# A change to a kernel

A Trainium2 kernel in raw Bass. Each change is traced through the code before it is run; then its result is given, and at the end why.

## The inputs

From the reference program:

~~~python
D_MODEL = 1024
BATCH = 1
SEQ = 512
DEPTH = 1
CONV_CH = D_MODEL
CONV_WIDTH = 31
HEAD_DIM = 64
N_Q_HEADS = D_MODEL // HEAD_DIM
N_KV_HEADS = N_Q_HEADS // 8
GROUP = N_Q_HEADS // N_KV_HEADS
WINDOW = 128
ROT_DIM = HEAD_DIM // 4
ROPE_THETA = 500000.0
W_CONV_COLS = 2 * CONV_CH
W_Q_COLS = N_Q_HEADS * HEAD_DIM
W_KV_COLS = N_KV_HEADS * HEAD_DIM
W_GATE_COLS = 2 * D_MODEL
IN_COLS = W_CONV_COLS + W_Q_COLS + 2 * W_KV_COLS + W_GATE_COLS
N_EXPERTS = 32
TOP_K = 4
D_EXPERT = D_MODEL
SWIGLU_LIMIT = 7.0
SWIGLU_ALPHA = 1.702
EXPERT_BLOCK = 128
RMS_EPS = 1e-5
LN_EPS = 1e-5
kernel_name = "hybrid_conformer_swa_sink_moe_block"
F32 = jnp.float32
_drawn_inputs = setup_inputs
def setup_inputs(seed: int = 0) -> dict:
    key = jax.random.key(seed)
    ks = jax.random.split(key, 20)
    L, D, C, E, F = DEPTH, D_MODEL, CONV_CH, N_EXPERTS, D_EXPERT
    nrm = lambda k, shape, fan: jax.random.normal(k, shape, F32) * (fan ** -0.5)
    x = jax.random.normal(ks[0], (BATCH, SEQ, D), F32)
    positions = jnp.broadcast_to(jnp.arange(SEQ, dtype=jnp.int32), (BATCH, SEQ))
    return {
        "x": x,
        "positions": positions,
        "g_mix_norm": 1.0 + 0.02 * jax.random.normal(ks[1], (L, D), F32),
        "w_in": nrm(ks[2], (L, D, IN_COLS), D),
        "w_dw": nrm(ks[3], (L, CONV_WIDTH, C), CONV_WIDTH),
        "b_dw": 0.01 * jax.random.normal(ks[4], (L, C), F32),
        "g_conv_ln": 1.0 + 0.02 * jax.random.normal(ks[5], (L, C), F32),
        "b_conv_ln": 0.01 * jax.random.normal(ks[6], (L, C), F32),
        "w_conv_out": nrm(ks[7], (L, C, D), C),
        "attn_sinks": 0.5 * jax.random.normal(ks[8], (L, N_Q_HEADS), F32),
        "w_attn_out": nrm(ks[9], (L, N_Q_HEADS * HEAD_DIM, D), N_Q_HEADS * HEAD_DIM),
        "w_out": nrm(ks[10], (L, D, D), D),
        "g_ffn_norm": 1.0 + 0.02 * jax.random.normal(ks[11], (L, D), F32),
        "w_router": nrm(ks[12], (L, D, E), D),
        "b_router": 0.01 * jax.random.normal(ks[13], (L, E), F32),
        "w_mlp1": nrm(ks[14], (L, E, D, 2 * F), D),
        "b_mlp1": 0.01 * jax.random.normal(ks[15], (L, E, 2 * F), F32),
        "w_mlp2": nrm(ks[16], (L, E, F, D), F),
        "b_mlp2": 0.01 * jax.random.normal(ks[17], (L, E, D), F32),
        "g_final": 1.0 + 0.02 * jax.random.normal(ks[18], (D,), F32),
    }
def setup_inputs(seed=0):
    import zlib
    import numpy as np
    out = dict(_drawn_inputs(seed))
    spreads = {}
    factors = {'b_conv_ln': 2.803, 'attn_sinks': 5.901, 'b_mlp1': 8.0, 'b_mlp2': 8.0, 'g_final': 2.906}
    for name, (base, spread) in spreads.items():
        noise = np.random.default_rng([zlib.crc32(name.encode()), seed]).standard_normal(out[name].shape)
        drawn = base * np.exp(spread * noise) if base else spread * noise
        out[name] = __import__('jax').numpy.asarray(drawn.astype(out[name].dtype))
    for name, factor in factors.items():
        out[name] = (out[name] * factor).astype(out[name].dtype)
    return out
~~~

## The kernel

This version passes the check below. Parts that the changes do not touch are left out, as marked.

~~~python
from contextlib import ExitStack
import numpy as np
import concourse.bass as bass
from concourse import mybir
F32 = mybir.dt.float32
BF16 = mybir.dt.bfloat16
I32 = mybir.dt.int32
ALU = mybir.AluOpType
ACT = mybir.ActivationFunctionType
AX = mybir.AxisListType
P = 128
D = 1024
SEQ = 512
TT = SEQ // P
KB = D // P
TAPS = 31
HALO = TAPS - 1
CW = SEQ + HALO
HEADS = 16
KV = 2
HD = 64
WIN = 128
SCALE = HD ** -0.5
EPS = 1e-5
E = 32
TOPK = 4
CAP = 96
G = 32
NG = CAP // G
FC = 256
LIMIT = 7.0
ALPHA = 1.702
MORE = (SEQ * TOPK) // CAP
NSLOT = 4
NU = 16
C_CONV, C_Q, C_KV, C_GATE, C_COUT, C_AOUT, C_WOUT, N_CHUNK = 0, 16, 24, 28, 44, 52, 60, 68
SKIP = 27
def used(n):
    return n + 1 if isinstance(n, int) and n < SKIP else n
def loads(n):
    return n // NSLOT + 1 - (n > SKIP and n % NSLOT == SKIP % NSLOT)
K_ID, K_MEAN, K_ONE, K_ROT, K_MASK = 0, 128, 256, 384, 512
K_FREQ = K_MASK + 512
K_HALFPI = K_FREQ + 1
K_PAD = K_HALFPI + 1
K_ROW = K_PAD + NG
K_P = K_ROW + NG
K_W = K_P + 1
B_TRI, B_ONE, B_SLOT = 0, 128, 256
HOT = NG * P + CAP
B_TOK = B_SLOT + HOT
B_W = B_TOK + TT * 3
V_DW, V_BDW, V_GLN, V_BLN, V_GMIX, V_BR = 0, 248, 256, 264, 272, 280
V_W = 281
TWO_PI = 2.0 * np.pi
PI_A = 6.28125
PI_B = float(np.floor((TWO_PI - PI_A) * 2**20) / 2**20)
PI_C = float(TWO_PI - PI_A - PI_B)
ROUND = 1.5 * 2.0**23
MASKED = -1e30
UNROUTED = 4096.0
class Tensors:
    pass
class Chain:
    def __init__(self, eng, sem):
        self.eng, self.sem, self.n = eng, sem, 0
    def add(self, ins):
        ins.then_inc(self.sem, 1)
        self.n += 1
    def sync(self, back=0, base=0):
        self.eng.wait_ge(self.sem, base + self.n - back)
    def link(self, ins, base=0):
        self.add(ins)
        self.sync(0, base)
def at(ap3, i):
    return ap3[:, bass.ds(i, 1), :].rearrange("p a n -> p (a n)")
def halves(ap, n):
    return ap.rearrange("p (a n) -> p a n", n=n)
def dense_half(nc, t):
    bank = t.bank
    ident = t.kf[:, K_ID:K_ID + P]
    eps = t.eps[:, 0:1]
    with nc.Block() as block:
        @block.sync
        def _(sp):
            sp.dma_start(t.kf[:, :], t.d_kf).then_inc(t.s_const, 16)
            for q in range(4):
                sp.dma_start(t.xT[:, 2 * q:2 * q + 2, :], t.d_xT[:, 2 * q:2 * q + 2, :]).then_inc(t.s_xT[q], 16)
            for s in range(NSLOT):
                sp.dma_start(t.wring[:, s, :], t.d_dense[s]).then_inc(t.s_w[s], 16)
            with sp.Fori(1, C_KV // NSLOT) as r:
                for s in range(NSLOT):
                    sp.wait_ge(t.s_prod, (r - 1) * NSLOT + s + 1)
                    sp.dma_start(t.wring[:, s, :], t.d_dense[bass.ds(r * NSLOT + s, 1)].rearrange("a p n -> (a p) n")).then_inc(t.s_w[s], 16)
            for n in range(C_KV, C_GATE + NSLOT):
                if n != SKIP:
                    if n - NSLOT != SKIP:
                        sp.wait_ge(t.s_prod, used(n - NSLOT))
                    sp.dma_start(t.wring[:, n % NSLOT, :], t.d_dense[n]).then_inc(t.s_w[n % NSLOT], 16)
            with sp.Fori(C_GATE // NSLOT + 1, N_CHUNK // NSLOT) as r:
                for s in range(NSLOT):
                    sp.wait_ge(t.s_prod, (r - 1) * NSLOT + s)
                    sp.dma_start(t.wring[:, s, :], t.d_dense[bass.ds(r * NSLOT + s, 1)].rearrange("a p n -> (a p) n")).then_inc(t.s_w[s], 16)
            sp.wait_ge(t.s_stat, 3)
            sp.wait_ge(t.s_ln, KB)
            sp.dma_start(t.h[:, :, :], t.d_x.rearrange("(a p) d -> p a d", p=P)).then_inc(t.s_x, 16)
            sp.wait_ge(t.s_merge, 2 * KB)
            for k in range(KB):
                sp.dma_start(t.w1[:, k, :], t.d_w1[0, k * P:(k + 1) * P, :]).then_inc(t.s_w1[k], 16)
            for j in range(4):
                sp.dma_start(t.w2[:, j, :, :], t.d_w2[0, j * FC:(j + 1) * FC, :].rearrange("(a p) n -> p a n", p=P)).then_inc(t.s_w2[j], 16)
            for j in range(TT):
                sp.wait_ge(t.s_u2, j + 1)
                sp.dma_start(t.d_u2[j * P:(j + 1) * P, :], t.u2[:, j, :]).then_inc(t.s_u2out, 16)
            sp.wait_ge(t.s_list, 1)
            sp.dma_start(t.d_list, t.listcol[:, :]).then_inc(t.s_listout, 16)
            sp.wait_ge(t.s_listout, 16)
            sp.dma_start(t.lists[:, :], t.d_list.rearrange("p c -> (p c)").unsqueeze(0)).then_inc(t.s_listin, 16)
            for j in range(TT):
                sp.wait_ge(t.s_acc, 2 * j + 2)
                sp.dma_start(t.d_acc[j * P:(j + 1) * P, :], t.h[:, j, :]).then_inc(t.s_accout, 16)
            sp.wait_ge(t.s_listin, 16)
            sp.wait_ge(t.s_u2out, 16 * TT)
            sp.wait_ge(t.s_accout, 16 * TT)
        @block.gpsimd
        def _(pool):
            pool.memset(t.cT[:, :, 0:HALO], 0.0).then_inc(t.s_zero, 1)
            pool.memset(t.kT[:, :, 0:WIN], 0.0).then_inc(t.s_zero, 1)
            pool.memset(t.v[:, 0, :], 0.0).then_inc(t.s_zero, 1)
            pool.wait_ge(t.s_rope, 2)
            pool.memset(t.zrow[:, :], 0.0).then_inc(t.s_zero, 1)
            pool.wait_ge(t.s_zero, 4)
            pool.dma_start(t.d_acc[SEQ:SEQ + P, :], t.zrow[:, :]).then_inc(t.s_scat, 48)
        @block.scalar
        def _(act):
# ... lines 136 to 150 left out
            with act.Fori(0, C_Q // NSLOT) as r:
                for s in range(2):
                    act.wait_ge(t.s_prod, r * 4 + s * 2 + 1)
                    act.activation(t.cT[:, bass.ds(r * 2 + s, 1), HALO:CW].rearrange("p a n -> p (a n)"), bank[2 * s][:, :], ACT.Copy).then_inc(t.s_evac, 1)
                    act.wait_ge(t.s_prod, r * 4 + s * 2 + 2)
                    act.activation(at(t.gates, r * 2 + s + KB), bank[2 * s + 1][:, :], ACT.Sigmoid).then_inc(t.s_evac, 1)
# ... lines 157 to 210 left out
        def _(pe):
            def product(out, s, rhs):
                for k in range(KB):
                    mm = pe.matmul(out, t.wring[:, s, k * P:(k + 1) * P], rhs[:, k, :], start=(k == 0), stop=(k == KB - 1))
                mm.then_inc(t.s_prod, 1)
# ... lines 216 to 240 left out
            for n in range(C_GATE, C_COUT):
                s = n % NSLOT
                pe.wait_ge(t.s_w[s], 16 * loads(n))
                pe.wait_ge(t.s_evac, n - 3 if n < C_GATE + 3 else n - NSLOT)
                product(bank[s][:, :], s, t.uT)
                i = n - C_GATE
# ... lines 247 to 359 left out
        def _(dve):
# ... lines 361 to 371 left out
            step.link(dve.tensor_scalar(t.ang[:, :], t.ang[:, :], 3.1415925, -3.1415925, ALU.min, ALU.max))
            dve.tensor_scalar(t.cos[:, :], t.ang[:, :], -1.0, None, ALU.mult).then_inc(t.s_ang, 1)
            dve.wait_ge(t.s_ang, 1)
            dve.tensor_tensor(t.cos[:, :], t.cos[:, :], t.ang[:, :], ALU.max).then_inc(t.s_ang, 1)
            dve.wait_ge(t.s_root, 1)
            step.link(dve.reciprocal(t.rstd[:, :], t.rstd[:, :]))
# ... lines 378 to 385 left out
                def tap(k):
                    return t.cT[:, bass.ds(i, 1), k:k + SEQ].rearrange("p a n -> p (a n)")
                def weight(k):
                    return t.chan[:, bass.ds(i * TAPS + V_DW + k, 1)]
# ... lines 390 to 412 left out
            for k in range(KB):
                dve.tensor_tensor(t.cv[:, k, :], t.cv[:, k, :], bank[6][:, :], ALU.subtract).then_inc(t.s_cent, 1)
            dve.wait_ge(t.s_cent, KB)
            dve.wait_ge(t.s_root, 2)
# ... lines 417 to 466 left out
            for j in range(TT):
                for c in range(2):
                    dve.tensor_tensor(t.h[:, j, c * SEQ:(c + 1) * SEQ], t.h[:, j, c * SEQ:(c + 1) * SEQ], bank[2 * j + c][:, :], ALU.add).then_inc(t.s_h, 1)
            dve.wait_ge(t.s_h, 2 * TT)
            dve.wait_ge(t.s_late, 32)
# ... lines 472 to 478 left out
            dve.wait_ge(t.s_route, 1)
            dve.tensor_scalar(t.lT[:, :], bank[4][:, 0:P], t.chan[:, V_BR:V_BR + 1], None, ALU.add).then_inc(t.s_lt, 1)
            dve.wait_ge(t.s_route, 2)
            step.link(dve.tensor_copy(t.logits[:, :, :], halves(bank[5][:, 0:P], E)))
            for j in range(TT):
                step.add(dve.max(t.top[:, j, :], t.logits[:, j, :]))
            step.sync()
            dve.tensor_scalar(t.nv1[:, :].unsqueeze(2), t.top[:, :, 0:1], -1.0, None, ALU.mult).then_inc(t.s_top, 1)
            v4 = t.top[:, :, TOPK - 1:TOPK].to_broadcast([P, TT, E])
            step.add(dve.tensor_tensor(t.sel[:, :, :], t.logits[:, :, :], v4, ALU.is_gt))
            step.link(dve.tensor_tensor(t.tie[:, :, :], t.logits[:, :, :], v4, ALU.is_equal))
            step.link(dve.tensor_reduce(t.room[:, :], t.sel[:, :, :], AX.X, ALU.add))
            step.link(dve.tensor_scalar(t.room[:, :], t.room[:, :], -1.0, float(TOPK), ALU.mult, ALU.add))
            for j in range(TT):
                step.add(dve.tensor_tensor_scan(t.rank[:, j, :], t.kf[:, K_ONE:K_ONE + E], t.tie[:, j, :], 0.0, ALU.mult, ALU.add))
# ... lines 494 to 499 left out
            step.link(dve.tensor_tensor(t.gate[:, :, :], t.gexp[:, :, :], t.sel[:, :, :], ALU.mult))
            step.link(dve.tensor_reduce(t.room[:, :], t.gate[:, :, :], AX.X, ALU.add))
            step.link(dve.reciprocal(t.room[:, :], t.room[:, :]))
            dve.tensor_tensor(t.gate[:, :, :], t.gate[:, :, :], t.room[:, :].unsqueeze(2).to_broadcast([P, TT, E]), ALU.mult).then_inc(t.s_gate, 1)
            dve.wait_ge(t.s_route, 4)
            step.link(dve.tensor_scalar(t.tie[:, :, :], t.sel[:, :, :], -UNROUTED, UNROUTED, ALU.mult, ALU.add))
            step.add(dve.tensor_tensor(t.place[:, :, :], halves(bank[6][:, 0:TT * E], E), t.tie[:, :, :], ALU.add))
            step.link(dve.tensor_copy(t.cnt[:, :], bank[7][:, 0:E]))
            step.link(dve.tensor_scalar(t.more[:, :], t.cnt[:, :], float(CAP), None, ALU.is_gt))
            for m in range(2, -(-SEQ // CAP)):
                step.link(dve.scalar_tensor_tensor(t.more[:, :], t.cnt[:, :], float(CAP * m), t.more[:, :], ALU.is_gt, ALU.add))
            step.link(dve.tensor_tensor_scan(t.run[:, :], t.kf[:, K_ONE:K_ONE + E], t.more[:, :], 0.0, ALU.mult, ALU.add))
            extra, own, before, isx = (t.tmp[:, c:c + 1] for c in range(4))
            pnum = t.kf[:, K_P:K_P + 1]
            step.link(dve.tensor_scalar(extra, pnum, float(E), None, ALU.subtract))
            step.add(dve.tensor_scalar(isx, pnum, float(E), None, ALU.is_ge))
            step.link(dve.tensor_scalar(t.below[:, :], t.run[:, :], extra, None, ALU.is_le))
            step.link(dve.tensor_reduce(own, t.below[:, :], AX.X, ALU.add))
            step.link(dve.tensor_tensor(t.below[:, :], t.below[:, :], t.more[:, :], ALU.mult))
            step.link(dve.tensor_reduce(before, t.below[:, :], AX.X, ALU.add))
            step.link(dve.tensor_scalar(own, own, float(E - 1), pnum, ALU.min, ALU.subtract))
            step.link(dve.tensor_tensor(own, own, isx, ALU.mult))
            step.add(dve.tensor_scalar(t.listcol[:, 0:1], own, pnum, None, ALU.add))
            step.link(dve.tensor_tensor(extra, extra, before, ALU.subtract))
            step.link(dve.tensor_scalar(extra, extra, 1.0, float(CAP), ALU.add, ALU.mult))
            step.link(dve.tensor_tensor(extra, extra, isx, ALU.mult))
            step.link(dve.tensor_scalar(t.listcol[:, 1:2], t.run[:, E - 1:E], float(E), None, ALU.add))
            dve.sem_inc(t.s_list, 1)
            dve.tensor_scalar(t.diag[:, :], ident, extra, None, ALU.mult).then_inc(t.s_diag, 1)
            for j in range(TT):
                step.add(dve.tensor_copy(t.bring[:, j, :, 0:3], t.kb[:, B_TOK + 3 * j:B_TOK + 3 * j + 3].unsqueeze(1).to_broadcast([P, E, 3])))
            dve.wait_ge(t.s_gate, 1)
            dve.wait_ge(t.s_route, 5)
            step.add(dve.tensor_copy(t.gT[:, :], bank[5][:, P:2 * P]))
            step.link(dve.tensor_copy(t.bring[:, :, :, 3], t.gate[:, :, :]))
            dve.sem_inc(t.s_gT, 1)
            step.link(dve.tensor_tensor(t.gate[:, :, :], t.gate[:, :, :], t.bring[:, :, :, 3], ALU.subtract))
            step.link(dve.tensor_copy(t.bring[:, :, :, 4], t.gate[:, :, :]))
            step.link(dve.tensor_tensor(t.gate[:, :, :], t.gate[:, :, :], t.bring[:, :, :, 4], ALU.subtract))
            step.link(dve.tensor_copy(t.bring[:, :, :, 5], t.gate[:, :, :]))
            for j in range(TT):
                for c in range(2):
                    dve.wait_ge(t.s_bias, 2 * j + c + 1)
                    dve.tensor_tensor(t.h[:, j, c * SEQ:(c + 1) * SEQ], t.h[:, j, c * SEQ:(c + 1) * SEQ], bank[2 * (j % 2) + c][:, :], ALU.add).then_inc(t.s_acc, 1)
            dve.wait_ge(t.s_first, 1)
            dve.tensor_copy(t.first[:, :], bank[4][:, 0:P]).then_inc(t.s_efirst, 1)
def mixture(nc, t):
    bank = t.bank
    ident = t.kf[:, K_ID:K_ID + P]
    PT, PX, PY = (5, 0, 1), (3, 4), (6, 7)
    with nc.Block() as block:
        def expert_of(eng, i):
            return eng.value_load(t.lists[0:1, bass.ds(i * 2, 1)], min_val=0, max_val=E - 1)
        def block_count(eng):
            return eng.value_load(t.lists[0:1, 1:2], min_val=E, max_val=E + MORE)
        @block.sync
        def _(sp):
            n = block_count(sp)
            with sp.Fori(0, n - 1) as i:
                e = expert_of(sp, i + 1)
                for k in range(KB):
                    sp.wait_ge(t.s_w1used, i * KB + k + 1)
                    sp.dma_start(t.w1[:, k, :], t.d_w1[bass.ds(e, 1), k * P:(k + 1) * P, :].rearrange("a p n -> (a p) n")).then_inc(t.s_w1[k], 16)
                for j in range(4):
                    sp.wait_ge(t.s_w2used, i * 4 + j + 1)
                    sp.dma_start(t.w2[:, j, :, :], t.d_w2[bass.ds(e, 1), j * FC:(j + 1) * FC, :].rearrange("e (a p) n -> p (e a) n", p=P)).then_inc(t.s_w2[j], 16)
        @block.gpsimd
        def _(pool):
            n = block_count(pool)
            def gather():
                pool.indirect_dma_start(out=t.xg[:, :], out_offset=None, in_=t.d_u2, in_offset=bass.IndirectOffsetOnAxis(ap=t.gidx[:, 0:1], axis=0)).then_inc(t.s_gather, 16)
            pool.wait_ge(t.s_gidx, 1)
            gather()
            with pool.Fori(0, n) as i:
                pool.wait_ge(t.s_gidx, i + 2)
                pool.wait_ge(t.s_xt, i * 2 + 2)
                pool.sem_inc(t.s_go, 1)
                gather()
                for g in range(NG):
                    pool.wait_ge(t.s_ysb, i * NG + g + 2)
                    pool.wait_ge(t.s_sidx, i + 1)
                    pool.sem_inc(t.s_go, 1)
                    pool.indirect_dma_start(out=t.d_acc4, out_offset=bass.IndirectOffsetOnAxis(ap=t.sidx[:, g:g + 1], axis=0), in_=t.ysb[:, g, :],
                                            in_offset=None, compute_op=ALU.add).then_inc(t.s_scat, 16)
            pool.wait_ge(t.s_gather, n * 16 + 16)
            pool.wait_ge(t.s_scat, n * 48 + 48)
        @block.scalar
        def _(act):
            n = block_count(act)
            def turn(i):
                act.wait_ge(t.s_xt, i * 2 + 1)
                act.activation(t.xe[:, 0:4, :], halves(bank[PX[0]][:, 0:4 * CAP], CAP), ACT.Copy).then_inc(t.s_xe, 1)
            act.dma_start(t.b1[:, :], t.d_b1[0]).then_inc(t.s_b1, 16)
            turn(0)
            with act.Fori(0, n) as i:
                for g in range(NG):
                    act.wait_ge(t.s_glu, i * NG + g + 1)
                    act.activation(t.sig[:, g, :], t.hb[:, g, 0:FC], ACT.Sigmoid, scale=ALPHA).then_inc(t.s_sig, 1)
                e = expert_of(act, i + 1)
                act.dma_start(t.b1[:, :], t.d_b1[bass.ds(e, 1)].rearrange("a p n -> (a p) n")).then_inc(t.s_b1, 16)
                turn(i + 1)
                act.wait_ge(t.s_scat, i * 48 + 48)
                for g in range(NG):
                    if g < NG - 1:
                        act.wait_ge(t.s_y, i * (NG - 1) + g + 1)
                    else:
                        act.wait_ge(t.s_w2used, i * 4 + 4)
                    act.activation(t.ysb[:, g, :], bank[PY[g % 2]][:, 0:FC], ACT.Copy, scale=t.sgate[:, bass.ds(i * NG + g, 1)]).then_inc(t.s_ysb, 1)
            act.wait_ge(t.s_b1, n * 16 + 16)
            act.sem_inc(t.s_go, 1)
        @block.tensor
        def _(pe):
            n = block_count(pe)
            def dispatch(i):
                e = expert_of(pe, i)
                pe.wait_ge(t.s_hot, i + 1)
                for g in range(NG):
                    for j in range(TT):
                        pe.matmul(bank[5][:, 8 * g:8 * g + 6], t.hot[:, j, g * P:(g + 1) * P], t.bring[:, j, bass.ds(e, 1), :].rearrange("p a n -> p (a n)"),
                                  start=(j == 0), stop=(j == TT - 1))
                for j in range(TT):
                    mm = pe.matmul(bank[5][0:CAP, 32:35], t.hot[:, j, NG * P:], t.bring[:, j, bass.ds(e, 1), 0:3].rearrange("p a n -> p (a n)"),
                                   start=(j == 0), stop=(j == TT - 1), tile_position=(0, 0))
                mm.then_inc(t.s_disp, 1)
            def turn(i):
                pe.wait_ge(t.s_gather, i * 16 + 16)
                for c in range(2):
                    for x in range(4):
                        k = 4 * c + x
                        mm = pe.transpose(bank[PX[c]][:, x * CAP:(x + 1) * CAP], t.xg[:, k * P:(k + 1) * P], ident[0:CAP, 0:CAP])
                    mm.then_inc(t.s_xt, 1)
            def up(k, g):
                for c in range(4):
                    cols = t.w1[:, k, :].rearrange("p (a n) -> p a n", a=2)[:, :, c * FC:(c + 1) * FC]
                    mm = pe.matmul(halves(bank[g][c * G:(c + 1) * G, :], FC), t.xe[:, k, g * G:(g + 1) * G], cols,
                                   start=(k == 0), stop=(k == KB - 1), tile_position=(0, c * G))
                return mm
            def turn_act(i, g):
                pe.wait_ge(t.s_a, i * NG + g + 1)
                for x in range(2):
                    mm = pe.transpose(bank[PT[g]][:, x * P:(x + 1) * P], t.a[:, g, x * P:(x + 1) * P], ident)
                mm.then_inc(t.s_at, 1)
            def down(i, g):
                pe.wait_ge(t.s_ae, i * NG + g + 1)
                pe.wait_ge(t.s_ysb, i * NG + (2 if g == 2 else 1))
                for b in range(4):
                    if g == 0:
                        pe.wait_ge(t.s_w2[b], i * 16 + 16)
                    for x in range(2):
                        for c in range(4):
                            mm = pe.matmul(bank[PY[g % 2]][c * G:(c + 1) * G, 0:FC], t.aT[:, g, x, b * G:(b + 1) * G], t.w2[:, b, x, c * FC:(c + 1) * FC],
                                           start=(b == 0 and x == 0), stop=(b == 3 and x == 1), tile_position=(0, c * G))
                    if g == NG - 1:
                        mm.then_inc(t.s_w2used, 1)
                if g < NG - 1:
                    mm.then_inc(t.s_y, 1)
            dispatch(0)
            turn(0)
            with pe.Fori(0, n) as i:
                pe.wait_ge(t.s_xe, i * 2 + 2)
                pe.wait_ge(t.s_hfree, i * NG + NG)
                for k in range(4):
                    pe.wait_ge(t.s_w1[k], i * 16 + 16)
                    for g in range(NG):
                        mm = up(k, g)
                    mm.then_inc(t.s_w1used, 1)
                    if k == 0:
                        pe.wait_ge(t.s_slots, i + 1)
                        dispatch(i + 1)
                for g in range(NG):
                    for k in range(4, KB):
                        if g == 0:
                            pe.wait_ge(t.s_w1[k], i * 16 + 16)
                        mm = up(k, g)
                        if g == NG - 1:
                            mm.then_inc(t.s_w1used, 1)
                    if g < NG - 1:
                        mm.then_inc(t.s_up, 1)
                pe.wait_ge(t.s_slots, i + 2)
                turn_act(i, 0)
                turn(i + 1)
                turn_act(i, 1)
                down(i, 0)
                turn_act(i, 2)
                down(i, 1)
                down(i, 2)
        @block.vector
        def _(dve):
            n = block_count(dve)
            dve.sem_inc(t.s_hfree, NG)
            dve.sem_inc(t.s_ysb, 1)
            def find(i, chain, base):
                e = expert_of(dve, i)
                for j in range(TT):
                    ins = dve.tensor_scalar(t.hot[:, j, :], t.kb[:, B_SLOT:B_SLOT + HOT], t.first[:, bass.ds(i, 1)],
                                            t.place[:, j, bass.ds(e, 1)], ALU.add, ALU.is_equal)
                    if j < TT - 1:
                        chain.add(ins)
                chain.sync(0, base)
                ins.then_inc(t.s_hot, 1)
            def slots(i, chain, base):
                dve.wait_ge(t.s_disp, i + 1)
                chain.add(dve.tensor_copy(t.slot[:, :, :], bank[5][:, 0:24].rearrange("p (a n) -> p a n", n=8)[:, :, 0:6]))
                dve.tensor_copy(t.rowf[:, 0:2], bank[5][0:CAP, 32:34]).then_inc(t.s_slots, 1)
                chain.sync(0, base)
                dve.wait_ge(t.s_slots, i + 2)
                q, r, one = (t.slot[:, :, c] for c in range(3))
                chain.add(dve.tensor_tensor(t.rowf[:, 2:3], t.rowf[:, 0:1], t.rowf[:, 1:2], ALU.add))
                chain.add(dve.tensor_tensor(q, q, r, ALU.add))
                chain.link(dve.tensor_tensor(one, one, t.kf[:, K_PAD:K_PAD + NG], ALU.mult), base)
                dve.tensor_scalar(t.gidx[:, :], t.rowf[:, 2:3], 0.25, None, ALU.mult).then_inc(t.s_gidx, 1)
                chain.add(dve.tensor_tensor(q, q, t.kf[:, K_ROW:K_ROW + NG], ALU.add))
                chain.link(dve.tensor_tensor(t.slot[:, :, 3], t.slot[:, :, 3], t.slot[:, :, 4], ALU.add), base)
                chain.link(dve.tensor_tensor(t.srow[:, bass.ds(i * NG, NG)], q, one, ALU.add), base)
                chain.link(dve.tensor_tensor(t.sgate[:, bass.ds(i * NG, NG)], t.slot[:, :, 3], t.slot[:, :, 5], ALU.add), base)
            def turn(i):
                dve.wait_ge(t.s_xt, i * 2 + 2)
                dve.tensor_copy(t.xe[:, 4:8, :], halves(bank[PX[1]][:, 0:4 * CAP], CAP)).then_inc(t.s_xe, 1)
            def gated(i, g, chain, base):
                if g < NG - 1:
                    dve.wait_ge(t.s_up, i * (NG - 1) + g + 1)
                else:
                    dve.wait_ge(t.s_w1used, i * KB + KB)
                if g == 0:
                    dve.wait_ge(t.s_b1, i * 16 + 16)
                dve.tensor_tensor(t.hb[:, g, :], bank[g][:, :], t.b1[:, :], ALU.add).then_inc(t.s_hfree, 1)
                dve.wait_ge(t.s_hfree, i * NG + g + 1 + NG)
                dve.tensor_scalar(t.hb[:, g, 0:FC], t.hb[:, g, 0:FC], LIMIT, None, ALU.min).then_inc(t.s_glu, 1)
                chain.link(dve.tensor_scalar(t.hb[:, g, FC:], t.hb[:, g, FC:], LIMIT, -LIMIT, ALU.min, ALU.max), base)
                dve.wait_ge(t.s_glu, i * NG + g + 1)
                chain.link(dve.scalar_tensor_tensor(t.a[:, g, :], t.hb[:, g, FC:], 1.0, t.hb[:, g, 0:FC], ALU.add, ALU.mult), base)
            def swiglu(i, g):
                dve.wait_ge(t.s_sig, i * NG + g + 1)
                dve.tensor_tensor(t.a[:, g, :], t.a[:, g, :], t.sig[:, g, :], ALU.mult).then_inc(t.s_a, 1)
            def turned(i, g):
                dve.wait_ge(t.s_at, i * NG + g + 1)
                dve.tensor_copy(t.aT[:, g, :, :], halves(bank[PT[g]][:, 0:2 * P], P)).then_inc(t.s_ae, 1)
            pre = Chain(dve, t.s_pre)
            dve.sem_inc(t.s_slots, 1)
            find(0, pre, 0)
            slots(0, pre, 0)
            turn(0)
            STEPS = 3 + 8 + 2 * NG
            with dve.Fori(0, n) as i:
# ... lines 744 to 746 left out
                dve.wait_ge(t.s_scat, i * 48 + 48)
                dve.tensor_copy(t.sidx[:, :], t.srow[:, bass.ds(i * NG, NG)]).then_inc(t.s_sidx, 1)
                for g in range(2):
                    gated(i, g, step, base)
# ... lines 751 to 761 left out
        def _(sp):
            sp.dma_start(t.gfin[:, :], t.d_gfin.partition_broadcast(P)).then_inc(t.s_fin, 16)
            for j in range(TT):
                sp.dma_start(t.h[:, j, :], t.d_acc[j * P:(j + 1) * P, :]).then_inc(t.s_hin[j], 16)
            for j in range(TT):
                sp.wait_ge(t.s_res, j + 1)
                sp.dma_start(t.out[j * P:(j + 1) * P, :], t.u2[:, j, :]).then_inc(t.s_out, 16)
            sp.wait_ge(t.s_out, 16 * TT)
        @block.scalar
        def _(act):
            for j in range(TT):
                act.wait_ge(t.s_hin[j], 16)
                act.activation(t.u2[:, j, :], t.h[:, j, :], ACT.Square, accum_out=t.ss[:, j:j + 1]).then_inc(t.s_fss, 1)
                act.wait_ge(t.s_fss, j + 1)
                act.activation(t.ss[:, j:j + 1], t.ss[:, j:j + 1], ACT.Sqrt, bias=t.eps[:, 0:1], scale=1.0 / D).then_inc(t.s_froot, 1)
        @block.vector
        def _(dve):
            dve.wait_ge(t.s_fin, 16)
            for j in range(TT):
                dve.wait_ge(t.s_froot, j + 1)
                dve.reciprocal(t.ss[:, j:j + 1], t.ss[:, j:j + 1]).then_inc(t.s_frec, 1)
                dve.wait_ge(t.s_frec, j + 1)
                dve.scalar_tensor_tensor(t.u2[:, j, :], t.h[:, j, :], t.ss[:, j:j + 1], t.gfin[:, :], ALU.mult, ALU.mult).then_inc(t.s_res, 1)
def build(nc, io):
    with ExitStack() as ctx:
# ... lines 787 to 794 left out
        t.d_sinks = io["d_sinks"]
        t.d_wr = io["d_wr"]
        t.d_gffn = io["d_gffn"]
        t.d_gfin = io["d_gfin"]
        t.d_b2 = io["d_b2"]
        t.d_b1 = io["d_b1"]
        t.d_w1 = io["d_w1"]
        t.d_w2 = io["d_w2"]
        t.out = io["out"]
        def sb(name, shape, dt=F32):
            return ctx.enter_context(nc.sbuf_tensor(name, shape, dt))
        def sem(name):
            return ctx.enter_context(nc.semaphore(name))
        def sems(name, n):
            return [sem(f"{name}_{i}") for i in range(n)]
        t.d_acc = nc.dram_tensor("acc", (SEQ + P, D), F32, kind="Internal").ap()
        t.d_acc4 = t.d_acc.rearrange("r (c n) -> (r c) n", n=FC)
        t.d_u2 = nc.dram_tensor("u2_rows", (SEQ, D), F32, kind="Internal").ap()
        t.d_list = nc.dram_tensor("block_list", (P, 2), I32, kind="Internal").ap()
        big = sb("big", [P, 24576])
        t.w1 = big[:, 0:16384].rearrange("p (k n) -> p k n", k=KB)
        t.w2 = big[:, 16384:24576].rearrange("p (j a n) -> p j a n", j=4, a=2)
        t.qT = halves(big[:, 0:4096], SEQ)
        t.gates = halves(big[:, 4096:12288], SEQ)
        t.cT = halves(big[:, 12288:12288 + KB * CW], CW)
        t.cv = halves(big[:, 16640:20736], SEQ)
        t.kT = halves(big[:, 20736:22016], SEQ + WIN)
        t.v = halves(big[:, 22016:22656], P)
        xT = sb("xT", [P, 4096])
        t.xT = t.oT = halves(xT[:, :], SEQ)
        t.u2 = halves(xT[:, :], D)
        uT = sb("uT", [P, 4096])
        t.uT = halves(uT[:, :], SEQ)
        t.h = halves(uT[:, :], D)
        ring = sb("ring", [P, 4096])
        t.wring = halves(ring[:, :], D)
        t.xg = ring[0:CAP, 0:1024]
# ... lines 832 to 834 left out
        t.gfin = ring[:, 0:1024]
        mix = sb("mix", [P, 4096])
        t.mix = t.u2T = halves(mix[:, :], SEQ)
        t.a = halves(mix[:, 0:768], FC)
        t.aT = mix[:, 768:1536].rearrange("p (g x n) -> p g x n", g=NG, x=2)
        t.ysb = halves(mix[:, 1536:2304], FC)
        t.hot = halves(mix[:, 2304:2304 + TT * HOT // 2].bitcast(BF16), HOT)
        sm = sb("sm", [P, 2048])
        t.sm = sm[:, :].rearrange("p (u x n) -> p u x n", u=2, x=4)
        t.gffn, t.b2, t.kb32 = sm[:, 0:1024], sm[:, 1024:2048], sm[:, 0:B_W]
        t.pT = sb("pT", [P, 2, 4, P])
        rope = sb("rope", [P, 1024])
        t.sin, t.cos, t.junk = rope[:, 0:512], rope[:, 512:1024], rope[:, :]
        angles = sb("angles", [P, 1024])
        t.ang, t.pos_i, t.zrow = angles[:, 0:512], angles[:, 512:1024].bitcast(I32), angles[:, :]
        t.rstd, t.odd, t.b1 = (sb(x, [P, 512]) for x in ("rstd", "odd", "b1"))
        t.kf, t.kb, t.chan = sb("kf", [P, K_W]), sb("kb", [P, B_W], BF16), sb("chan", [P, V_W])
        t.sinks, t.wr, t.eps = sb("sinks_sb", [P, HEADS]), sb("wr", [P, KB * E]), sb("eps", [P, 1])
        t.negm, t.rsum, t.esink, t.mx = (sb(x, [P, NU, 4]) for x in ("negm", "rsum", "esink", "mx"))
        t.ss, t.nv1, t.room = (sb(x, [P, TT]) for x in ("ss", "nv1", "room"))
        t.lT, t.gT, t.diag, t.first = (sb(x, [P, P]) for x in ("lT", "gT", "diag", "first"))
        t.logits, t.sel, t.tie, t.rank, t.gexp, t.gate, t.place = (
            sb(x, [P, TT, E]) for x in ("logits", "sel", "tie", "rank", "gexp", "gate", "place"))
        t.selb, t.top = sb("selb", [P, TT, E], BF16), sb("top", [P, TT, 8])
        t.cnt, t.more, t.run, t.below = (sb(x, [P, E]) for x in ("cnt", "more", "run", "below"))
        t.tmp, t.listcol, t.lists = sb("tmp", [P, 4]), sb("listcol", [P, 2], I32), sb("lists", [1, 2 * P], I32)
        t.bring = sb("bring", [P, TT, E, 6], BF16)
        t.slot, t.rowf, t.gidx, t.sidx = sb("slot", [P, NG, 6]), sb("rowf", [CAP, 3]), sb("gidx", [CAP, 1], I32), sb("sidx", [P, NG], I32)
        t.srow, t.sgate = sb("srow", [P, NG * 64]), sb("sgate", [P, NG * 64])
        t.bank = [ctx.enter_context(nc.psum_tensor(f"bank{i}", [P, 512], F32)) for i in range(8)]
        t.s_const = sem("s_const")
        t.s_sq = sem("s_sq")
        t.s_stat = sem("s_stat")
        t.s_eps = sem("s_eps")
        t.s_root = sem("s_root")
        t.s_ang = sem("s_ang")
        t.s_rope = sem("s_rope")
        t.s_prod = sem("s_prod")
        t.s_evac = sem("s_evac")
        t.s_gated = sem("s_gated")
        t.s_cent = sem("s_cent")
        t.s_lnt = sem("s_lnt")
        t.s_lns = sem("s_lns")
        t.s_ln = sem("s_ln")
# ... lines 879 to 922 left out
        t.s_w1used = sem("s_w1used")
        t.s_w2used = sem("s_w2used")
# ... lines 925 to 932 left out
        t.s_sig = sem("s_sig")
        t.s_y = sem("s_y")
        t.s_hot = sem("s_hot")
        t.s_disp = sem("s_disp")
        t.s_a = sem("s_a")
        t.s_at = sem("s_at")
        t.s_ae = sem("s_ae")
        t.s_hfree = sem("s_hfree")
        t.s_up = sem("s_up")
        t.s_slots = sem("s_slots")
        t.s_pre = sem("s_pre")
        t.s_step = sem("s_step")
# ... lines 945 to 952 left out
        t.s_w = sems("s_w", NSLOT)
        t.s_w1 = sems("s_w1", KB)
        t.s_w2 = sems("s_w2", 4)
        t.s_hin = sems("s_hin", TT)
# ... lines 957 to 959 left out
def constants():
    p = np.arange(P)
    kf = np.zeros((P, K_W), np.float32)
    kf[:, K_ID:K_ID + P] = np.eye(P)
    kf[:, K_MEAN:K_MEAN + P] = 1.0 / D
    kf[:, K_ONE:K_ONE + P] = 1.0
    rot = HD // 8
    for head in range(2):
        for d in range(rot):
            kf[head * HD + d + rot, K_ROT + head * HD + d] = -1.0
            kf[head * HD + d, K_ROT + head * HD + d + rot] = 1.0
            freq = np.float32(500000.0) ** np.float32(-2.0 * d / (2 * rot))
            kf[head * HD + d, K_FREQ] = kf[head * HD + d + rot, K_FREQ] = freq
    q, k = np.arange(WIN)[:, None] + WIN, np.arange(2 * WIN)[None, :]
    band = (q - k >= 0) & (q - k < WIN)
    kf[:, K_MASK:K_MASK + 256] = np.where(band, 0.0, MASKED)
    kf[:, K_MASK + 256:K_MASK + 512] = np.where(band & (k >= WIN), 0.0, MASKED)
    kf[:, K_HALFPI] = np.pi / 2
    tile, token = p // G, p % G
    for g in range(NG):
        pad = 4 * (SEQ + g * G + token)
        kf[:, K_PAD + g] = -pad
        kf[:, K_ROW + g] = pad + tile
    kf[:, K_P] = p
    kb = np.zeros((P, B_W), np.float32)
    kb[:, B_TRI:B_TRI + P] = p[:, None] < p[None, :]
    kb[:, B_ONE:B_ONE + P] = 1.0
    for g in range(NG):
        kb[:, B_SLOT + g * P:B_SLOT + (g + 1) * P] = g * G + token[None, :]
    kb[:, B_SLOT + NG * P:B_SLOT + HOT] = np.arange(CAP)
    for j in range(TT):
        kb[:, B_TOK + 3 * j:B_TOK + 3 * j + 3] = np.stack([np.full(P, 4 * P * j), 4 * p, np.ones(P)], 1)
    return kf, kb
def lay_out(a):
    def blocks(w):
        n = w.shape[1] // P
        return w.reshape(KB, P, n, P).transpose(2, 1, 0, 3).reshape(n, P, KB * P)
    def by_channel(v):
        return v.reshape(KB, P).T
    w_in = a["w_in"][0]
    conv_value, conv_gate, wq, wk, wv, gates = np.split(w_in, np.cumsum([D, D, D, KV * HD, KV * HD]), axis=1)
    pairs = np.stack([blocks(conv_value), blocks(conv_gate)], 1).reshape(16, P, D)
    twice = np.concatenate([wk[:, 0:HD], wk[:, 0:HD], wk[:, HD:], wk[:, HD:]], 1)
    dense = np.concatenate([
        pairs, blocks(wq), blocks(twice), blocks(wv), np.zeros((1, P, D), np.float32), blocks(gates),
        blocks(a["w_conv_out"][0]), blocks(a["w_attn_out"][0]), a["w_out"][0].reshape(KB, P, D)])
    kf, kb = constants()
    w_dw = a["w_dw"][0].reshape(TAPS, KB, P).transpose(2, 1, 0).reshape(P, KB * TAPS)
    router_bias = np.tile(a["b_router"][0], TT).reshape(P, 1)
    chan = np.concatenate([w_dw] + [by_channel(a[x][0]) for x in ("b_dw", "g_conv_ln", "b_conv_ln", "g_mix_norm")] + [router_bias], 1)
    sinks = a["attn_sinks"][0].reshape(4, 2, 2).transpose(0, 2, 1).reshape(HEADS)
    b1 = a["b_mlp1"][0].reshape(E, 2, 4, FC).transpose(0, 2, 1, 3).reshape(E, 4, 1, 2 * FC)
    return {
        "d_kf": kf, "d_kb": kb, "d_dense": dense, "d_chan": chan,
        "d_x": a["x"][0], "d_xT": a["x"][0].T.reshape(KB, P, SEQ).transpose(1, 0, 2),
        "d_pos": a["positions"].astype(np.int32).reshape(SEQ), "d_sinks": sinks,
        "d_wr": a["w_router"][0].reshape(KB, P, E).transpose(1, 0, 2).reshape(P, KB * E),
        "d_gffn": a["g_ffn_norm"][0], "d_gfin": a["g_final"],
        "d_b2": np.tile(a["b_mlp2"][0], (TT, 1)), "d_b1": np.broadcast_to(b1, (E, 4, G, 2 * FC)).reshape(E, P, 2 * FC),
        "d_w1": a["w_mlp1"][0], "d_w2": a["w_mlp2"][0],
    }
def kernel(**inputs):
    import concourse.bacc as bacc
    from concourse.bass_utils import run_bass_kernel_spmd as run
    arrays = {k: np.ascontiguousarray(v) for k, v in lay_out({k: np.asarray(v) for k, v in inputs.items()}).items()}
    nc = bacc.Bacc("TRN2", target_bir_lowering=False, num_devices=1)
    io = {name: nc.dram_tensor(f"in_{name}", x.shape, mybir.dt.from_np(x.dtype), kind="ExternalInput").ap() for name, x in arrays.items()}
    io["out"] = nc.dram_tensor("out_rows", (SEQ, D), F32, kind="ExternalOutput").ap()
    build(nc, io)
    r = run(nc, [{f"in_{k}": v for k, v in arrays.items()}], core_ids=[0])
    return r.results[0]["out_rows"].reshape(1, SEQ, D)
~~~

## The check

Each version is built for the chip and then run in the instruction-level simulator with its race detector on. The run must end, and the outputs must be finite and agree with the reference within bounds. A version can fail by a data race, a semaphore race, a deadlock, NaN or inf, wrong values, a read of memory that it has not written, or a refusal by the build. The simulator fills memory that was never written with NaN and refuses most reads of bytes that still belong to an earlier tile.

## Change 1, to the kernel above

~~~diff
--- before.py
+++ after.py
@@ -32,6 +32,7 @@
 ALPHA = 1.702
 MORE = (SEQ * TOPK) // CAP
 NSLOT = 4
+LIST = 3
 NU = 16
 C_CONV, C_Q, C_KV, C_GATE, C_COUT, C_AOUT, C_WOUT, N_CHUNK = 0, 16, 24, 28, 44, 52, 60, 68
 SKIP = 27
@@ -45,7 +46,8 @@
 K_PAD = K_HALFPI + 1
 K_ROW = K_PAD + NG
 K_P = K_ROW + NG
-K_W = K_P + 1
+K_E = K_P + 1
+K_W = K_E + E
 B_TRI, B_ONE, B_SLOT = 0, 128, 256
 HOT = NG * P + CAP
 B_TOK = B_SLOT + HOT
@@ -523,7 +525,13 @@
             step.link(dve.tensor_tensor(extra, extra, before, ALU.subtract))
             step.link(dve.tensor_scalar(extra, extra, 1.0, float(CAP), ALU.add, ALU.mult))
             step.link(dve.tensor_tensor(extra, extra, isx, ALU.mult))
-            step.link(dve.tensor_scalar(t.listcol[:, 1:2], t.run[:, E - 1:E], float(E), None, ALU.add))
+            step.add(dve.tensor_scalar(t.listcol[:, 1:2], t.run[:, E - 1:E], float(E), None, ALU.add))
+            step.link(dve.tensor_scalar(own, own, pnum, None, ALU.add))
+            step.link(dve.tensor_scalar(t.below[:, :], t.kf[:, K_E:K_E + E], own, None, ALU.is_equal))
+            step.link(dve.tensor_tensor(t.below[:, :], t.below[:, :], t.cnt[:, :], ALU.mult))
+            step.link(dve.tensor_reduce(own, t.below[:, :], AX.X, ALU.add))
+            step.link(dve.tensor_tensor(own, own, extra, ALU.subtract))
+            step.link(dve.tensor_scalar(t.listcol[:, 2:3], own, 0.0, None, ALU.max))
             dve.sem_inc(t.s_list, 1)
             dve.tensor_scalar(t.diag[:, :], ident, extra, None, ALU.mult).then_inc(t.s_diag, 1)
             for j in range(TT):
@@ -549,7 +557,7 @@
     PT, PX, PY = (5, 0, 1), (3, 4), (6, 7)
     with nc.Block() as block:
         def expert_of(eng, i):
-            return eng.value_load(t.lists[0:1, bass.ds(i * 2, 1)], min_val=0, max_val=E - 1)
+            return eng.value_load(t.lists[0:1, bass.ds(i * LIST, 1)], min_val=0, max_val=E - 1)
         def block_count(eng):
             return eng.value_load(t.lists[0:1, 1:2], min_val=E, max_val=E + MORE)
         @block.sync
@@ -639,7 +647,7 @@
                 for x in range(2):
                     mm = pe.transpose(bank[PT[g]][:, x * P:(x + 1) * P], t.a[:, g, x * P:(x + 1) * P], ident)
                 mm.then_inc(t.s_at, 1)
-            def down(i, g):
+            def down(i, g, last):
                 pe.wait_ge(t.s_ae, i * NG + g + 1)
                 pe.wait_ge(t.s_ysb, i * NG + (2 if g == 2 else 1))
                 for b in range(4):
@@ -649,40 +657,56 @@
                         for c in range(4):
                             mm = pe.matmul(bank[PY[g % 2]][c * G:(c + 1) * G, 0:FC], t.aT[:, g, x, b * G:(b + 1) * G], t.w2[:, b, x, c * FC:(c + 1) * FC],
                                            start=(b == 0 and x == 0), stop=(b == 3 and x == 1), tile_position=(0, c * G))
-                    if g == NG - 1:
+                    if g == last:
                         mm.then_inc(t.s_w2used, 1)
-                if g < NG - 1:
+                if g < last:
                     mm.then_inc(t.s_y, 1)
+            def work(i, groups):
+                last = groups - 1
+                for k in range(4):
+                    pe.wait_ge(t.s_w1[k], i * 16 + 16)
+                    for g in range(groups):
+                        mm = up(k, g)
+                    mm.then_inc(t.s_w1used, 1)
+                    if k == 0:
+                        pe.wait_ge(t.s_slots, i + 1)
+                        dispatch(i + 1)
+                for g in range(groups):
+                    for k in range(4, KB):
+                        if g == 0:
+                            pe.wait_ge(t.s_w1[k], i * 16 + 16)
+                        mm = up(k, g)
+                        if g == last:
+                            mm.then_inc(t.s_w1used, 1)
+                    if g < last:
+                        mm.then_inc(t.s_up, 1)
+                if groups < NG:
+                    pe.wait_ge(t.s_w1used, i * KB + KB)
+                    pe.sem_inc(t.s_up, 1)
+                pe.wait_ge(t.s_slots, i + 2)
+                turn_act(i, 0)
+                turn(i + 1)
+                turn_act(i, 1)
+                down(i, 0, last)
+                if groups == NG:
+                    turn_act(i, 2)
+                down(i, 1, last)
+                if groups == NG:
+                    down(i, 2, last)
+                else:
+                    pe.wait_ge(t.s_w2used, i * 4 + 4)
+                    pe.sem_inc(t.s_y, 1)
+                    pe.sem_inc(t.s_at, 1)
             dispatch(0)
             turn(0)
             with pe.Fori(0, n) as i:
                 pe.wait_ge(t.s_xe, i * 2 + 2)
                 pe.wait_ge(t.s_hfree, i * NG + NG)
-                for k in range(4):
-                    pe.wait_ge(t.s_w1[k], i * 16 + 16)
-                    for g in range(NG):
-                        mm = up(k, g)
-                    mm.then_inc(t.s_w1used, 1)
-                    if k == 0:
-                        pe.wait_ge(t.s_slots, i + 1)
-                        dispatch(i + 1)
-                for g in range(NG):
-                    for k in range(4, KB):
-                        if g == 0:
-                            pe.wait_ge(t.s_w1[k], i * 16 + 16)
-                        mm = up(k, g)
-                        if g == NG - 1:
-                            mm.then_inc(t.s_w1used, 1)
-                    if g < NG - 1:
-                        mm.then_inc(t.s_up, 1)
-                pe.wait_ge(t.s_slots, i + 2)
-                turn_act(i, 0)
-                turn(i + 1)
-                turn_act(i, 1)
-                down(i, 0)
-                turn_act(i, 2)
-                down(i, 1)
-                down(i, 2)
+                tokens = pe.value_load(t.lists[0:1, bass.ds(i * LIST + 2, 1)], min_val=0, max_val=SEQ)
+                with pe.If(tokens > (NG - 1) * G):
+                    work(i, NG)
+                with pe.Else():
+                    work(i, NG - 1)
         @block.vector
         def _(dve):
             n = block_count(dve)
@@ -810,7 +834,7 @@
         t.d_acc = nc.dram_tensor("acc", (SEQ + P, D), F32, kind="Internal").ap()
         t.d_acc4 = t.d_acc.rearrange("r (c n) -> (r c) n", n=FC)
         t.d_u2 = nc.dram_tensor("u2_rows", (SEQ, D), F32, kind="Internal").ap()
-        t.d_list = nc.dram_tensor("block_list", (P, 2), I32, kind="Internal").ap()
+        t.d_list = nc.dram_tensor("block_list", (P, LIST), I32, kind="Internal").ap()
         big = sb("big", [P, 24576])
         t.w1 = big[:, 0:16384].rearrange("p (k n) -> p k n", k=KB)
         t.w2 = big[:, 16384:24576].rearrange("p (j a n) -> p j a n", j=4, a=2)
@@ -857,7 +881,7 @@
             sb(x, [P, TT, E]) for x in ("logits", "sel", "tie", "rank", "gexp", "gate", "place"))
         t.selb, t.top = sb("selb", [P, TT, E], BF16), sb("top", [P, TT, 8])
         t.cnt, t.more, t.run, t.below = (sb(x, [P, E]) for x in ("cnt", "more", "run", "below"))
-        t.tmp, t.listcol, t.lists = sb("tmp", [P, 4]), sb("listcol", [P, 2], I32), sb("lists", [1, 2 * P], I32)
+        t.tmp, t.listcol, t.lists = sb("tmp", [P, 4]), sb("listcol", [P, LIST], I32), sb("lists", [1, LIST * P], I32)
         t.bring = sb("bring", [P, TT, E, 6], BF16)
         t.slot, t.rowf, t.gidx, t.sidx = sb("slot", [P, NG, 6]), sb("rowf", [CAP, 3]), sb("gidx", [CAP, 1], I32), sb("sidx", [P, NG], I32)
         t.srow, t.sgate = sb("srow", [P, NG * 64]), sb("sgate", [P, NG * 64])
@@ -981,6 +1005,7 @@
         kf[:, K_PAD + g] = -pad
         kf[:, K_ROW + g] = pad + tile
     kf[:, K_P] = p
+    kf[:, K_E:K_E + E] = np.arange(E)
     kb = np.zeros((P, B_W), np.float32)
     kb[:, B_TRI:B_TRI + P] = p[:, None] < p[None, :]
     kb[:, B_ONE:B_ONE + P] = 1.0
~~~

### Trace

1. The hunks, in order.
   - `LIST = 3`; new constants `K_E` and a wider `K_W`.
   - DVE routing: `listcol[:, 1:2]` goes from `link` to `add`; six new steps on `own` and `below` fill `listcol[:, 2:3]`.
   - `expert_of` stride becomes `LIST`.
   - `down` takes `last`, which decides between `s_w2used` and `s_y`.
   - The PE loop body becomes `work(i, groups)`, chosen by `tokens`: 3 or 2 groups. The short form adds `sem_inc` on `s_up`, `s_y` and `s_at`.
   - `d_list`, `listcol` and `lists` widen; `constants()` fills `K_E`.

2. List arithmetic. Before the new lines, `own` is (min(own, 31) − p)·isx and `listcol[:, 0:1]` reads it. The following `step.link` on `extra` syncs on all earlier chain increments, so the read ends before `own` is rewritten. `own + pnum` is the expert. `below` becomes a one-hot over `K_E`, times `cnt`, summed to cnt[e]. Then `extra` (CAP times the extra block's rank, 0 for p < 32) is subtracted and the result clamped at 0. With cnt = 150: the first block gives 150, the extra block 54. Values are small integers, exact in fp32. `below` was last read by the linked reduce into `before`. The last `link` precedes `s_list`. `diag` still gets the unchanged `extra`. This hunk holds.

3. Layout. `lists` is [1, 384], filled from `d_list` flattened, so entry i sits at 3i, 3i+1, 3i+2. Count stays at index 1 (row 0, column 1). The largest row read is n ≤ 53, index 161, inside 384. `K_E` is filled before the `d_kf` load, whose shape comes from the array.

4. SBUF in bytes per partition. big 98304; xT, uT, ring, mix 65536; sm 8192; pT 4096; rope and angles 8192; rstd, odd, b1 6144; old kf 4132; kb 1496; chan 1124; sinks, wr, eps 1092; negm group 1024; ss group 48; four [P, P] 2048; seven [P, 4, 32] 3584; selb and top 384; cnt group 512; tmp, listcol, lists 1048; bring 1536; slot group 100; srow and sgate 1536. Sum 210128. Growth is 128 + 4 + 512 = 644, giving 210772 against about 212,800. About 2 KB remains; small alignment padding fits.

5. Counts in the short form, trip i = 0.
   - `s_w1used`: k = 0..3 one each, k = 4..7 at g = 1: 8.
   - `s_up`: g = 0 gives 1; after `wait_ge(t.s_w1used, 8)` the `sem_inc` gives 2.
   - `s_at`: two transposes plus one `sem_inc`: 3.
   - `s_y`: down 0 gives 1, the `sem_inc` gives 2. `s_w2used`: four from down 1.
   These match 8i+8, 2i+2, 3i+3, 2i+2 and 4i+4 on later trips (i = 5: 48, 12, 18, 12, 24), whichever branch ran before. The `sem_inc`s run on the sequencer, which the Trainium skill's PSUM page says does not wait for the engine; each stands behind a wait on a matmul-attached increment, so they do not fire early.

6. Does the skipped group leave bad data in the output? DVE `gated(i, 2)` reads `bank[2]`, not refilled in a short trip; it holds older data from a full trip or the dense phase (products rotate through `bank[s]` whole). That is written and finite. ACT writes `ysb[:, 2]` from bank 6, which holds group 0's result, scaled by `sgate`. With at most 64 tokens, slots 64..95 match nothing, so the gate is 0 and the scatter goes to padding rows. Values hold.

7. Banks 6 and 7 across trips. `down(i+1, 0)` waits `s_ysb` ≥ 3(i+1)+1, which needs all three ACT copies of trip i, the stale group 2 one included. Bank 2: the next `up(·, 2)` is behind `s_hfree` ≥ 3(i+1)+3, raised by `gated(i, 2)`. Both are covered.

8. Bank 1 is the remaining one: `PT[2]` is bank 1. DVE `turned(i, 2)` runs on every trip: `dve.wait_ge(t.s_at, i * NG + g + 1)`, then `tensor_copy(t.aT[:, g, :, :], halves(bank[PT[g]][:, 0:2 * P], P)).then_inc(t.s_ae, 1)`. What keeps PE's next `up(0, 1)` from writing bank 1 during that read?
   - Full form: `down(i, 2)` waits `s_ae` ≥ 3i+3, so the read has finished before PE leaves the trip.
   - Short form: `down(i, 2, last)` is not issued. PE waits only for `s_ae` 3i+1 and 3i+2, then `s_w2used`, then raises `s_at` to 3i+3 as its last act. That increment is what releases the DVE read.

9. The waits PE meets at the top of trip i+1, for i = 0 short: `s_xe` ≥ 4, `s_hfree` ≥ 6, `s_w1[0]` ≥ 32. `s_hfree` 6 is reached by `gated(0, 2)`, before the released read. `s_w1[0]` depends on SP's refill after `s_w1used` ≥ 1, early in trip 0. `s_xe` ≥ 4 needs ACT's `turn(1)` and DVE's `turn(1)`; only the latter could order DVE's `turned(0, 2)`, if it came later in DVE's program. That DVE order is in left-out lines 751 to 761. PE issues `turn(i + 1)` between `turn_act(i, 0)` and `turn_act(i, 1)`, so the matching DVE copy most naturally stands before `turned(i, 2)`; then no wait covers the read.

10. With that order, after `sem_inc(t.s_at, 1)` PE may issue `up(0, 0)` and then `up(0, 1)`, the latter writing all four quadrants of bank 1, columns 0..511, while DVE copies columns 0..255 of bank 1. The Trainium skill's PSUM page states that TensorE writing and VectorE reading one bank and quadrant together is a collision that nothing arbitrates. A slow weight load could separate them in time, but no PE wait before `up(0, 1)` shows that the read ended: the first later PE wait on `s_ae` is in `down(1, 0)`, after every `up` of trip 1.

11. Does this branch occur? 512·4 = 2048 assignments over 32 experts average 64, so many blocks have at most 64 tokens. The following block, of either kind, writes bank 1.

12. Remaining places. `aT[:, 2]`: written by `turned(i, 2)` after `s_at` 3i+3, which follows completed matmuls of PE; an earlier `down(·, 2)` read is over. `xe` rewriting is behind `s_xt`, later than every `up` of the trip. No cycle appears: the third `s_at` needs only `s_ae` 3i+2, and DVE's third transpose copy comes after the second. The legality of `pe.If` with a compared register is not shown by any printed line, nor contradicted.

13. Weighing. Counts, values, layout and space hold. The exposed access is the short trip's DVE read of bank 1 against the next trip's `up(0, 1)`, with the `s_ae` 3i+3 wait gone together with the skipped `down`. It rests on the unprinted DVE order placing `turn(i + 1)` before `turned(i, 2)`, the likelier arrangement. The forecast is a data race on PSUM bank 1; a pass would need the opposite order.

Verdict before the run: it fails with a data race (chance of passing: 23 in 100).

### Result

The version failed with a data race.

~~~text
PsumBankConflict: PSUM bank conflict (core 0): PE WRITE(bank1) and the earlier DVE READ(bank1) both use PSUM bank 1, partitions 0-31, and nothing orders them: the earlier instruction is DVE instruction #751 and engine PE is only synchronized with DVE instructions through #749.
Prior Instruction I-4319 : DVE TensorCopy wait:S[s_at]>=R[DVE_tmp_4301] out=[dt.float32@mix_set+1280:[[4096, 128], [1, 256]]] in=[dt.float32@bank1_set:[[512, 128], [1, 256]]]  update:S[s_ae]++1
Current Instruction I-3825 :  PE Matmult out=[dt.float32@bank1_set:[[512, 32], [1, 512]]] in=[dt.float32@big_set:[[24576, 128], [1024, 2], [1, 256]], dt.float32@ring_set+1056:[[4096, 128], [1, 32]]] start_tensor_calc=True stop_tensor_calc=False tile_size=(128, 32) tile_position=(0, 0) 
~~~

## Trying a fix

Steps 8 to 10 found it: DVE #751, the copy from `bank1` to `mix_set+1280`, is `turned(i, 2)`; PE's write from `ring_set+1056` is the next trip's `up(0, 1)`. PE is synchronized only through #749. After releasing `s_at`, the short form must await `s_ae` 3i+3.

~~~diff
--- before.py
+++ after.py
@@ -698,4 +698,5 @@
                     pe.sem_inc(t.s_y, 1)
                     pe.sem_inc(t.s_at, 1)
+                    pe.wait_ge(t.s_ae, i * NG + NG)
             dispatch(0)
             turn(0)
~~~

The count 3i+3 on `s_ae` comes only from the completed `turned(i, 2)`, so no later matmul can meet its read of bank 1. The wait stands after all three releases, `s_up`, `s_y` and `s_at`, so it withholds nothing DVE or ACT needs. Banks 0 and 5 have their `s_ae` waits; banks 6 and 7 have `s_ysb`. The remaining risk is a fault behind the first, in the left-out DVE lines or in stale group 2 data. Chance of passing: 88 in 100.

The patched version passed the check.

The run confirms that `pe.wait_ge(t.s_ae, i * NG + NG)` after the last release clears the reported pair and closes no cycle; the patched version was not run on a chip. It cures the fault and keeps the change whole. It gives up one overlap: PE now holds even the next `up(0, 0)`, which writes bank 0, until the bank 1 copy ends. No other printed place needs the same wait.

## Why change 1 failed

In the passing kernel `down(i, 2)` waited for `s_ae` ≥ 3i+3 on every trip, so PE left only after the copy out of bank 1.

The deciding rule, no unordered PE write and DVE read in one bank and quadrant, comes from the message and the Trainium skill's PSUM page. On a chip (not run) an overlap raises `PSUM_COLLISION`, status 1004. The short trip never uses the copied `aT[:, 2]`, so the error is the harm.

The trace in hindsight. Steps 8 to 10 decided it: the skipped `s_ae` wait, the `s_at` release, and `up(0, 1)` meeting the read of bank 1.

Step 3 is false in "index 161": row 53 is read only in column 0 by `expert_of`, index 159, and the last token count is at index 158; both lie inside 384, so nothing follows from it.

Steps 9 and 13 rested on the left-out DVE order of `turn(i + 1)` and `turned(i, 2)`. The result settles that doubt for the race: PE's synchronization ends before the copy. It also shows that `pe.If` builds and runs in the simulator. The trace named no second fault, and the patched version's pass showed none.

To carry over. When a conditional path skips a consumer but still releases its producer's read, list the waits that went with the skipped consumer. Check what now orders that read before the next write to the same bytes and, in PSUM, before another engine's next access to the same bank and quadrant.
